# Start-up of the fp32 split kernel: input loads, first weight unit on the tensor engine, and the input's squares

A Trainium2 kernel in raw Bass, reviewed for correctness before it was run.

## The reference

~~~python
import jax, jax.numpy as jnp
from jax import lax
import numpy as np
D_MODEL = 1024
BATCH = 1
SEQ = 512
DEPTH = 1
DEC_BATCH = 1
DEC_SEQ = 32
PAST_LEN = 512
CHUNK = 64
MIX_WIDTH = D_MODEL
WIDTH_A = MIX_WIDTH // 2
WIDTH_B = MIX_WIDTH - WIDTH_A
IN_COLS = 3 * WIDTH_A + 2 * WIDTH_B
CONV_A = 3
CONV_B = 31
N_KEYS = 128
N_EXPERTS = N_KEYS * N_KEYS
PEER_HEADS = 8
PEER_TOPK = 16
D_KEY = 128
PEER_BLOCK = 128
EPS = 1e-6
kernel_name = 'hymba_style_conv_hybrid_peer_stream_step'
def rmsnorm(x, g):
    xf = x.astype(jnp.float32)
    y = xf * lax.rsqrt(jnp.mean(xf * xf, axis=-1, keepdims=True) + EPS)
    return (y * g.astype(jnp.float32)).astype(x.dtype)
def layernorm(x, g, b):
    xf = x.astype(jnp.float32)
    mu = jnp.mean(xf, axis=-1, keepdims=True)
    xc = xf - mu
    y = xc * lax.rsqrt(jnp.mean(xc * xc, axis=-1, keepdims=True) + EPS)
    return (y * g.astype(jnp.float32) + b.astype(jnp.float32)).astype(x.dtype)
def causal_dwconv(hist, x, w):
    k = w.shape[0]
    xp = jnp.concatenate([hist.astype(x.dtype), x], axis=1)
    y = lax.conv_general_dilated(xp, w[:, None, :].astype(x.dtype), window_strides=(1,), padding='VALID',
                                 dimension_numbers=('NWC', 'WIO', 'NWC'), feature_group_count=x.shape[-1])
    return y, xp[:, -(k - 1):]
def token_mixers(xn, hist_a, hist_b, w_in, conv_a_w, conv_b_w, conv_b_b, conv_norm_g, conv_norm_b,
                 out_norm_a_g, out_norm_b_g, w_out):
    proj = jnp.einsum('bld,de->ble', xn, w_in)
    h_a, c_a, b_a, v_b, g_b = jnp.split(
        proj, [WIDTH_A, 2 * WIDTH_A, 3 * WIDTH_A, 3 * WIDTH_A + WIDTH_B], axis=-1)
    conv_out_a, new_a = causal_dwconv(hist_a, c_a * h_a, conv_a_w)
    y_a = rmsnorm(b_a * conv_out_a, out_norm_a_g)
    glu = v_b * jax.nn.sigmoid(g_b)
    conv_out_b, new_b = causal_dwconv(hist_b, glu, conv_b_w)
    z = jax.nn.silu(layernorm(conv_out_b + conv_b_b.astype(glu.dtype), conv_norm_g, conv_norm_b))
    y_b = rmsnorm(z, out_norm_b_g)
    y = jnp.einsum('ble,ed->bld', jnp.concatenate([y_a, y_b], axis=-1), w_out)
    return y, new_a, new_b
def peer_tokens(xt, w_q, sub_keys, u_experts, v_experts):
    q = jnp.einsum('td,de->te', xt, w_q).reshape(xt.shape[0], PEER_HEADS, 2, D_KEY)
    s = jnp.einsum('thpc,hpkc->thpk', q, sub_keys).astype(jnp.float32)
    s1, i1 = lax.top_k(s[:, :, 0], PEER_TOPK)
    s2, i2 = lax.top_k(s[:, :, 1], PEER_TOPK)
    cand = (s1[..., :, None] + s2[..., None, :]).reshape(xt.shape[0], PEER_HEADS, PEER_TOPK * PEER_TOPK)
    top_s, j = lax.top_k(cand, PEER_TOPK)
    e = (jnp.take_along_axis(i1, j // PEER_TOPK, axis=-1) * N_KEYS
         + jnp.take_along_axis(i2, j % PEER_TOPK, axis=-1))
    gate = jax.nn.softmax(top_s, axis=-1).astype(xt.dtype)
    u = jnp.take(u_experts, e, axis=0)
    v = jnp.take(v_experts, e, axis=0)
    act = jax.nn.gelu(jnp.einsum('td,thkd->thk', xt, u), approximate=False)
    return jnp.einsum('thk,thkd->td', gate * act, v)
def peer(xn, w_q, sub_keys, u_experts, v_experts):
    n, l, d = xn.shape
    t = n * l
    xt = xn.reshape(t, d)
    fn = lambda blk: peer_tokens(blk, w_q, sub_keys, u_experts, v_experts)
    if t % PEER_BLOCK == 0 and t > PEER_BLOCK:
        out = lax.map(fn, xt.reshape(t // PEER_BLOCK, PEER_BLOCK, d)).reshape(t, d)
    else:
        out = fn(xt)
    return out.reshape(n, l, d)
def trunk(x, hist_a, hist_b, norm_mix_g, w_in, conv_a_w, conv_b_w, conv_b_b, conv_norm_g, conv_norm_b,
          out_norm_a_g, out_norm_b_g, w_out, norm_ffn_g, w_q, sub_keys, u_experts, v_experts, final_norm_g):
    new_a, new_b = [], []
    for layer in range(DEPTH):
        y, ha, hb = token_mixers(rmsnorm(x, norm_mix_g[layer]), hist_a[layer], hist_b[layer], w_in[layer],
                                 conv_a_w[layer], conv_b_w[layer], conv_b_b[layer], conv_norm_g[layer],
                                 conv_norm_b[layer], out_norm_a_g[layer], out_norm_b_g[layer], w_out[layer])
        h = x + y
        x = h + peer(rmsnorm(h, norm_ffn_g[layer]), w_q[layer], sub_keys[layer], u_experts[layer], v_experts[layer])
        new_a.append(ha)
        new_b.append(hb)
    return rmsnorm(x, final_norm_g), jnp.stack(new_a), jnp.stack(new_b)
def setup_inputs(seed: int = 0) -> dict:
    key = jax.random.key(seed)
    ks = jax.random.split(key, 20)
    f32 = jnp.float32
    def nrm(k, shape, scale):
        return jax.random.normal(k, shape, f32) * scale
    def gain(k, shape):
        return 1.0 + 0.05 * jax.random.normal(k, shape, f32)
    return {
        'x_prompt': nrm(ks[0], (BATCH, SEQ, D_MODEL), 1.0),
        'x_sample': nrm(ks[1], (DEC_BATCH, DEC_SEQ, D_MODEL), 1.0),
        'cache_conv_a': nrm(ks[2], (DEPTH, DEC_BATCH, CONV_A - 1, WIDTH_A), 1.0),
        'cache_conv_b': nrm(ks[3], (DEPTH, DEC_BATCH, CONV_B - 1, WIDTH_B), 1.0),
        'norm_mix_g': gain(ks[4], (DEPTH, D_MODEL)),
        'w_in': nrm(ks[5], (DEPTH, D_MODEL, IN_COLS), D_MODEL ** -0.5),
        'conv_a_w': nrm(ks[6], (DEPTH, CONV_A, WIDTH_A), CONV_A ** -0.5),
        'conv_b_w': nrm(ks[7], (DEPTH, CONV_B, WIDTH_B), CONV_B ** -0.5),
        'conv_b_b': nrm(ks[8], (DEPTH, WIDTH_B), 0.02),
        'conv_norm_g': gain(ks[9], (DEPTH, WIDTH_B)),
        'conv_norm_b': nrm(ks[10], (DEPTH, WIDTH_B), 0.02),
        'out_norm_a_g': gain(ks[11], (DEPTH, WIDTH_A)),
        'out_norm_b_g': gain(ks[12], (DEPTH, WIDTH_B)),
        'w_out': nrm(ks[13], (DEPTH, MIX_WIDTH, D_MODEL), MIX_WIDTH ** -0.5),
        'norm_ffn_g': gain(ks[14], (DEPTH, D_MODEL)),
        'w_q': nrm(ks[15], (DEPTH, D_MODEL, PEER_HEADS * 2 * D_KEY), D_MODEL ** -0.5),
        'sub_keys': nrm(ks[16], (DEPTH, PEER_HEADS, 2, N_KEYS, D_KEY), D_KEY ** -0.5),
        'u_experts': nrm(ks[17], (DEPTH, N_EXPERTS, D_MODEL), D_MODEL ** -0.5),
        'v_experts': nrm(ks[18], (DEPTH, N_EXPERTS, D_MODEL), PEER_HEADS ** -0.5),
        'final_norm_g': gain(ks[19], (D_MODEL,)),
    }
def reference(x_prompt, x_sample, cache_conv_a, cache_conv_b, norm_mix_g, w_in, conv_a_w, conv_b_w, conv_b_b,
              conv_norm_g, conv_norm_b, out_norm_a_g, out_norm_b_g, w_out, norm_ffn_g, w_q, sub_keys,
              u_experts, v_experts, final_norm_g):
    zeros_a = jnp.zeros((DEPTH, x_prompt.shape[0], CONV_A - 1, WIDTH_A), x_prompt.dtype)
    zeros_b = jnp.zeros((DEPTH, x_prompt.shape[0], CONV_B - 1, WIDTH_B), x_prompt.dtype)
    y_prompt, conv_a_prompt, conv_b_prompt = trunk(
        x_prompt, zeros_a, zeros_b, norm_mix_g, w_in, conv_a_w, conv_b_w, conv_b_b, conv_norm_g, conv_norm_b,
        out_norm_a_g, out_norm_b_g, w_out, norm_ffn_g, w_q, sub_keys, u_experts, v_experts, final_norm_g)
    y_sample, conv_a_sample, conv_b_sample = trunk(
        x_sample, cache_conv_a, cache_conv_b, norm_mix_g, w_in, conv_a_w, conv_b_w, conv_b_b, conv_norm_g,
        conv_norm_b, out_norm_a_g, out_norm_b_g, w_out, norm_ffn_g, w_q, sub_keys, u_experts, v_experts,
        final_norm_g)
    return (y_prompt, y_sample, conv_a_prompt, conv_b_prompt, conv_a_sample, conv_b_sample)
_drawn_inputs = setup_inputs
def setup_inputs(seed=0):
    import zlib
    import numpy as np
    out = dict(_drawn_inputs(seed))
    spreads = {}
    factors = {'conv_norm_b': 3.316}
    for name, (base, spread) in spreads.items():
        noise = np.random.default_rng([zlib.crc32(name.encode()), seed]).standard_normal(out[name].shape)
        drawn = base * np.exp(spread * noise) if base else spread * noise
        out[name] = __import__('jax').numpy.asarray(drawn.astype(out[name].dtype))
    for name, factor in factors.items():
        out[name] = (out[name] * factor).astype(out[name].dtype)
    return out
~~~

## The kernel before

This version passed the check below.

Parts that the change does not touch are left out, as marked.

~~~python
from contextlib import ExitStack
import concourse.bass as bass
from concourse import mybir
F32 = mybir.dt.float32
F32R = mybir.dt.float32r
U32 = mybir.dt.uint32
I32 = mybir.dt.int32
F16 = mybir.dt.float16
ALU = mybir.AluOpType
ACT = mybir.ActivationFunctionType
AX_X = mybir.AxisListType.X
P = 128
D = 1024
KC = D // P
T_PROMPT, T_SAMPLE = 512, 32
T = T_PROMPT + T_SAMPLE
HALF = T // 2
WIDTH = 512
WC = WIDTH // P
TAPS_A, TAPS_B = 3, 31
HIST_A, HIST_B = TAPS_A - 1, TAPS_B - 1
PAD_A = 2 * HIST_A + T
PAD_B = 2 * HIST_B + T
HEADS, TOPK, NKEYS = 8, 16, 128
TILES = (T + P - 1) // P
EPS = 1e-6
POOL_Y = 3
Y_PIECES = ((POOL_Y, 5), (0, 2), (5, 7), (2, POOL_Y), (7, KC))
POOL_SQ = 3
SQ_X = KC - POOL_SQ
SQ_H = SQ_X + 3 * WC
SQ_Y = SQ_H + KC + 2
XQ = 4
RING = 4
N_IN, N_OUT, N_Q = 5 * WC, KC, 2 * HEADS
N_U = NKEYS
N_V = NKEYS
GROUP = 8
GROUPS = N_V // GROUP
QUARTER = 4
OUTPUTS = 2 * KC
FIRST_OUT = N_IN
FIRST_Q = FIRST_OUT + N_OUT
FIRST_U = FIRST_Q + N_Q
FIRST_V = FIRST_U + N_U
N_UNITS = FIRST_V + N_V
GATE_UP = 2.0 ** 14
GATHERED = 128
DENSE = T - GATHERED
DHALF = DENSE // 2
TILE_AT = tuple(t * P for t in range(TILES - 1)) + (DENSE,)
DTILES = TILES - 1
GT = 32
GTS = DENSE // GT
BATCH = 4
BATCHES = GT // BATCH
U_BEFORE = 14
U_AFTER = N_U // RING - U_BEFORE - GTS
LOW_LAP = FIRST_V // RING
SLOTS = HEADS * TOPK
ROWS_RING = 8
EARLY_HEADS = 1
DOTS_A_HEAD = 5
DOTS_A_GROUP = 6
DOTS_EARLY = (HEADS - EARLY_HEADS) * DOTS_A_HEAD
DOTS_BEFORE = DOTS_EARLY + GTS * DOTS_A_GROUP
FIRST_SUM, LAST_SUM = 3, N_V - 8
AHEAD = 3
# ... lines 69 to 77 left out
PARAMS = {}
N_PARAMS = 0
# ... lines 80 to 84 left out
CACHE_A = WC * 2 * HIST_A
N_CACHE = CACHE_A + WC * 2 * HIST_B
def build(nc, stream, x_t, params, sub_keys, u_rows, v_rows, final_g, y_t, y_rows, caches):
    gates_dram = nc.dram_tensor("gates_dram", (GTS, P, NKEYS, GT), F32, kind="Internal").ap()
    acts_dram = nc.dram_tensor("acts_dram", (N_U, P, DENSE), F32, kind="Internal").ap()
    with ExitStack() as ctx:
        def sb_in(stack, name, shape, dt=F32):
            return stack.enter_context(nc.sbuf_tensor(name, shape, dt))
        def sb(name, shape, dt=F32):
            return sb_in(ctx, name, shape, dt)
        def sem(name):
            return ctx.enter_context(nc.semaphore(name))
# ... lines 97 to 166 left out
        prod_hi = sb_in(values, "prod_hi", [P, RING, DENSE], F32R)
        prod_lo = sb_in(values, "prod_lo", [P, RING, DENSE], F32R)
        values.close()
        y_sb, gain_rows = y_all[:, :, 0:DENSE], y_all[:, :, DENSE:T]
        sq_f, y_rows_sb = sq_all[:, :, 0:DENSE], sq_all[:, :, DENSE:T]
        ps_unit = ctx.enter_context(nc.psum_tensor("ps_unit", [P, 4, 512], F32))
        ps_misc = ctx.enter_context(nc.psum_tensor("ps_misc", [P, 4, 512], F32))
        params_in = sem("params_in")
        x_in = [sem(f"x_in{q}") for q in range(XQ)]
        keys_in = sem("keys_in")
        raw_in = [sem(f"raw_in{s}") for s in range(RING)]
        hi_made = sem("hi_made")
        lo_made = sem("lo_made")
        low_made = sem("low_made")
        unit_done = sem("unit_done")
        act_took = sem("act_took")
        dve_took = sem("dve_took")
        consts_made = sem("consts_made")
        iota_made = sem("iota_made")
        ident_made = sem("ident_made")
        sq_made = sem("sq_made")
        x_sq_made = sem("x_sq_made")
        out_half_done = sem("out_half_done")
        late_out_done = sem("late_out_done")
        hid_made = sem("hid_made")
        sum_done = sem("sum_done")
        std_made = sem("std_made")
        sq_added = sem("sq_added")
        a_added = sem("a_added")
        silu_added = sem("silu_added")
        rstd_made = sem("rstd_made")
        nrm_made = sem("nrm_made")
        mov_hi_made = sem("mov_hi_made")
        mov_lo_made = sem("mov_lo_made")
        low_odd_made = sem("low_odd_made")
        in_scaled = sem("in_scaled")
        sigmoid_made = sem("sigmoid_made")
        pool_step = sem("pool_step")
        pad_a_made = sem("pad_a_made")
        taps_made = sem("taps_made")
        pads_ready = sem("pads_ready")
        conv_b_made = sem("conv_b_made")
        ya_made = sem("ya_made")
# ... lines 210 to 255 left out
        def halves(ap):
            return ap.rearrange("p (a b) -> p a b", a=2)
        def half(ap, a):
            return ap[:, a * HALF:(a + 1) * HALF]
        def dhalf(ap, a):
# ... lines 261 to 272 left out
        def wait_split(engine, lap, j, by_dve):
            if by_dve:
                engine.wait_ge(low_made, RING * (lap - LOW_LAP) + j + 1)
            else:
                engine.wait_ge(hi_made, RING * lap + j + 1)
                engine.wait_ge(lo_made, RING * lap + j + 1)
        def unit_psum(j):
            return ps_unit[:, 2 * (j % 2):2 * (j % 2) + 2, 0:HALF]
        def sum_psum(pair_of_banks):
            return ps_misc[:, 2 * pair_of_banks:2 * pair_of_banks + 2, 0:HALF]
        def tap_product(c, k):
            at = (k + TAPS_A * (c % 2)) * PAD_A
            return nrm[:].rearrange("p k t -> p (k t)")[:, at:at + HIST_A + T]
        tap_sums = [ps_misc[:, 2 * n:2 * n + 2, :].rearrange("p b n -> p (b n)")[:, 0:HIST_B + T] for n in range(2)]
        def out_psum(q):
            return sum_psum(q - 2) if q in (2, 3) else unit_psum(q)
        @block.sync
        def _(sp):
            def load(lap, j, by_dve=False):
                if not (isinstance(lap, int) and lap == 0):
                    wait_split(sp, lap - 1, j, by_dve)
                src = stream[bass.ds(RING * lap + j, 1)].rearrange("a p n -> p (a n)")
                sp.dma_start(raw[:, j, :], src).then_inc(raw_in[j], 16)
            def load_acts(quarter, s):
                for n in range(RING):
                    sp.wait_ge(act_saved[n], 16 * (quarter + 1))
                acts = acts_dram[bass.ds(QUARTER * quarter, QUARTER)].rearrange("e p t -> p e t")
                sp.dma_start(acts_in[:, s], acts).then_inc(acts_back[s], 16)
            def load_gates(group, s):
                g = gates_dram[:, :, bass.ds(GROUP * group, GROUP), :].rearrange("g p e t -> p g (e t)")
                sp.dma_start(gates_in[:, s].rearrange("p g e t -> p g (e t)"), g).then_inc(gates_back[s], 16)
            sp.dma_start(par[:], params).then_inc(params_in, 16)
            load(0, 0)
            for q in range(XQ):
                part = slice(q * KC // XQ, (q + 1) * KC // XQ)
                sp.dma_start(hid[:, part], x_t[:, part]).then_inc(x_in[q], 16)
            for j in range(1, RING):
                load(0, j)
            first_load = FIRST_V // RING - U_AFTER + 2
            with sp.Fori(1, first_load) as lap:
                for j in range(RING):
                    load(lap, j)
            sp.wait_ge(g_saved[0], 16 * ((GTS + 1) // 2))
            sp.wait_ge(g_saved[1], 16 * (GTS // 2))
            for s in range(2):
                load_gates(s, s)
                for j in range(RING):
                    load(first_load + s, j)
                load_acts(s, s)
            sp.wait_ge(act_took, N_IN + N_Q)
            sp.dma_start(gain_rows, final_g.rearrange("p (k n) -> p k n", k=KC)).then_inc(gain_in, 16)
            for lap in range(first_load + 2, FIRST_V // RING + 2):
                for j in range(RING):
                    load(lap, j, lap > LOW_LAP)
            def value_group(pair_lap, s, gates_too=True):
                group = 2 * pair_lap + s
                for q in range(2):
                    sp.wait_ge(prod_made, GROUP * group + QUARTER * (q + 1))
                    load_acts(2 * group + q + 2, q)
                    if q and gates_too:
# ... lines 333 to 338 left out
            value_group(GROUPS // 2 - 1, 0, gates_too=False)
            sp.wait_ge(y_rows_made, 1)
            sp.dma_start(y_rows.rearrange("p (k n) -> p k n", k=KC), y_rows_sb).then_inc(y_rows_saved, 16)
            sp.wait_ge(y_rows_saved, 16)
            sp.wait_ge(y_saved, 16 * 2 * len(Y_PIECES))
            sp.wait_ge(cache_saved, 16)
        @block.gpsimd
        def _(pool):
# ... lines 347 to 349 left out
            nc.gpsimd.memset(ident[:], 0.0).then_inc(ident_made, 1)
            pool.wait_ge(ident_made, 1)
            nc.gpsimd.affine_select(out=ident[:], in_=ident[:], compare_op=ALU.not_equal, fill=1.0, base=0,
                                    pattern=[[-1, P]], channel_multiplier=1).then_inc(ident_made, 1)
            def split_low(lap, j):
                pool.wait_ge(raw_in[j], 16 * (lap + 1))
                pool.wait_ge(hi_made, RING * lap + j + 1)
                if not (isinstance(lap, int) and lap == 0):
                    pool.wait_ge(unit_done, RING * (lap - 1) + j + 1)
                nc.gpsimd.tensor_tensor(w_lo[:, j, :], raw[:, j, :], w_hi[:, j, :].bitcast(F32),
                                        ALU.subtract).then_inc(lo_made, 1)
            steps = [0]
            def step(ins):
                ins.then_inc(pool_step, 1)
                steps[0] += 1
                pool.wait_ge(pool_step, steps[0])
            def times(out, a, b):
                return nc.gpsimd.tensor_tensor(out, a, b, ALU.mult)
            def plus(out, a, b):
                return nc.gpsimd.tensor_tensor(out, a, b, ALU.add)
            rstd_2 = std[:]
            split_low(0, 0)
            for k in range(KC - POOL_SQ, KC):
                pool.wait_ge(x_in[k * XQ // KC], 16)
                times(sq[:, k], hid[:, k], hid[:, k]).then_inc(x_sq_made, 1)
            split_low(0, 1)
            for u in range(N_IN):
                if u == 0:
                    split_low(0, 2)
                    split_low(0, 3)
                    pool.wait_ge(rstd_made, 1)
                elif 1 < u < N_IN - 1:
                    split_low((u + 2) // RING, (u + 2) % RING)
                if u == 2:
                    step(times(rstd_2, rstd[:], rstd[:]))
                c, part = (u - 2 * WC) // 3, (u - 2 * WC) % 3
                pool.wait_ge(act_took, u + 1)
                if u == 0:
                    continue
                if u < 2 * WC:
                    times(proj[:, u], proj[:, u], rstd[:]).then_inc(in_scaled, 1)
                    continue
                h, cc, b = (proj[:, 2 * WC + 3 * c + n] for n in range(3))
                if part == 1:
                    step(times(h, h, rstd_2))
                    pool.wait_ge(pads_ready, 1)
                    times(pad_a[:, c, HIST_A:HIST_A + T_PROMPT], h[:, 0:T_PROMPT], cc[:, 0:T_PROMPT])
                    times(pad_a[:, c, 2 * HIST_A + T_PROMPT:PAD_A], h[:, T_PROMPT:T],
                          cc[:, T_PROMPT:T]).then_inc(pad_a_made, 1)
                if part == 2:
                    times(b, b, rstd[:]).then_inc(pool_step, 1)
                    pool.wait_ge(taps_made, c + 1)
                    taps = [tap_product(c, k) for k in range(TAPS_A)]
                    plus(taps[0], taps[0], taps[1]).then_inc(pool_step, 1)
                    steps[0] += 2
                    pool.wait_ge(pool_step, steps[0])
                    plus(h[:, 0:T_PROMPT], taps[0][:, 0:T_PROMPT], taps[2][:, 0:T_PROMPT])
                    step(plus(h[:, T_PROMPT:T], taps[0][:, HIST_A + T_PROMPT:], taps[2][:, HIST_A + T_PROMPT:]))
                    times(h, h, b).then_inc(ya_made, 1)
            for u in range(N_IN + 1, FIRST_U):
                if u == FIRST_Q + 2:
                    for a in range(2):
                        if a == 1:
                            split_low(u // RING, u % RING)
                        for k in range(1, KC, 2):
                            pool.wait_ge(mov_hi_made, (2 + a) * KC + k + 1)
                            pool.wait_ge(nrm_made, a * KC + k + 1)
                            nc.gpsimd.tensor_tensor(half(mov_lo[:, k], a), half(nrm[:, k], a),
                                                    half(mov_hi[:, k], a).bitcast(F32),
# ... lines 419 to 421 left out
                if u == FIRST_OUT + RING:
                    for c in range(1, WC):
                        pool.wait_ge(sq_made, SQ_X + 2 * WC + c + 1)
                        ins = plus(sq[:, 0], sq[:, 0], sq[:, c])
                        if c < WC - 1:
                            step(ins)
                    ins.then_inc(silu_added, 1)
            def fetch(n):
                table, s = (u_rows, v_rows)[n // SLOTS], n % SLOTS
                if n >= ROWS_RING:
                    pool.wait_ge(row_used, n - ROWS_RING + 1)
                nc.gpsimd.indirect_dma_start(
                    out=rows[:, n % ROWS_RING, :], out_offset=None, in_=table,
# ... lines 435 to 437 left out
            for u in range(FIRST_U, RING * LOW_LAP):
                split_low(u // RING, u % RING)
                if u == FIRST_U + 6:
                    pool.wait_ge(expert_made, 1)
                    pool.wait_ge(rows_placed, 1)
                while fetched < fetched_by(u):
                    fetch(fetched)
                    fetched += 1
            for n in range(fetched, 2 * SLOTS):
                fetch(n)
            pool.wait_ge(y_gained, POOL_Y)
            for a in range(2):
                pool.wait_ge(rstd_made, 7 + a)
                for k in range(POOL_Y):
                    times(dhalf(y_sb[:, k], a), dhalf(y_sb[:, k], a), dhalf(rstd[:], a)).then_inc(y_made_pool, 1)
        @block.tensor
        def _(pe):
            def unit(lap, j, hi, lo, chunk_ready=None):
                u = RING * lap + j
                pe.wait_ge(hi_made, u + 1)
                pe.wait_ge(lo_made, u + 1)
                out = unit_psum(j)
                for k in range(KC):
                    if chunk_ready:
                        chunk_ready(k)
                    for n, (w, m) in enumerate(((w_hi, hi), (w_hi, lo), (w_lo, hi))):
                        for a in range(2):
                            last = nc.tensor.matmul(out[:, a, :], w[:, j, k * P:(k + 1) * P],
                                                    m[:, k, a * HALF:(a + 1) * HALF],
                                                    start=(k == 0 and n == 0), stop=(k == KC - 1 and n == 2))
                last.then_inc(unit_done, 1)
            def channel_sum(src, ks, chunks, to, n_sq=None):
                for k in ks:
                    if n_sq is not None:
                        pe.wait_ge(sq_made, n_sq + k + 1)
                    for a in range(2):
                        last = nc.tensor.matmul(sum_psum(to)[:, a, :], ones[:], src(k)[:, a * HALF:(a + 1) * HALF],
                                                start=(k == 0), stop=(k == chunks - 1))
                    if k == chunks - 1:
                        last.then_inc(sum_done, 1)
            def total(squares, n, last_made, to, halves_of=(0, 1)):
                for src, last_one in ((squares[:, 0], False), (squares[:, KC - 1], True)):
                    if last_one:
                        pe.wait_ge(*last_made)
                    else:
                        pe.wait_ge(sq_added, n)
                    for a in halves_of:
                        last = nc.tensor.matmul(sum_psum(to)[:, a, :], ones[:], half(src, a),
                                                start=not last_one, stop=last_one)
                last.then_inc(sum_done, 1)
            def x_ready(k):
                pe.wait_ge(mov_hi_made, k + 1)
                pe.wait_ge(mov_lo_made, k + 1)
            def squares_ready(k):
                for at, n, made, src in ((2, POOL_SQ, x_sq_made, sq[:, KC - 1]), (KC - 3, 1, sq_added, sq[:, 0])):
                    if k == at:
                        pe.wait_ge(made, n)
                        for a in range(2):
                            last = nc.tensor.matmul(sum_psum(0)[:, a, :], ones[:], half(src, a),
                                                    start=(k == 2), stop=(k != 2))
                        if k != 2:
                            last.then_inc(sum_done, 1)
            pe.wait_ge(consts_made, 2)
            for j in range(RING):
                if j >= 2:
                    pe.wait_ge(act_took, j - 1)
                unit(0, j, mov_hi, mov_lo, (x_ready, squares_ready, None, None)[j])
            with pe.Fori(1, N_IN // RING) as lap:
                for j in range(RING):
                    pe.wait_ge(act_took, RING * lap + j - 1)
                    unit(lap, j, mov_hi, mov_lo)
            def out_unit(group, n):
                j = n % RING
                ready = KC + group * WC if n == 0 else None
                u = FIRST_OUT + group * WC + n
                pe.wait_ge(hi_made, u + 1)
                pe.wait_ge(lo_made, u + 1)
                for o in range(2):
                    q = KC * group + 2 * n + o
                    if q in (2, 3):
                        pe.wait_ge(std_made, 5 - q)
                    elif q > 3:
                        pe.wait_ge(dve_took, q - 3 if q < 6 else q - 1)
                    out = out_psum(q)
                    for k in range(WC):
                        if ready and o == 0:
                            pe.wait_ge(mov_hi_made, ready + k + 1)
                            pe.wait_ge(mov_lo_made, ready + k + 1)
                        for m, (w, mov) in enumerate(((w_hi, mov_hi), (w_hi, mov_lo), (w_lo, mov_hi))):
                            for a in range(2):
                                at = (WC * o + k) * P
                                last = nc.tensor.matmul(out[:, a, :], w[:, j, at:at + P],
                                                        mov[:, WC * group + k, a * HALF:(a + 1) * HALF],
                                                        start=(k == 0 and m == 0), stop=(k == WC - 1 and m == 2))
                    last.then_inc(unit_done if o else out_half_done, 1)
            pe.wait_ge(conv_b_made, WC)
            channel_sum(lambda c: proj[:, 2 * c], range(WC), WC, 0)
            channel_sum(lambda c: sq[:, c], range(WC), WC, 1, SQ_X + WC - 1)
            pe.wait_ge(a_added, 1)
            pe.wait_ge(sq_made, SQ_X + 2 * WC)
            channel_sum(lambda n: sq[:, (WC, KC - 1)[n]], range(2), 2, 0)
            pe.wait_ge(act_took, N_IN)
# ... lines 540 to 546 left out
            for n in range(WC - 1):
                out_unit(1, n)
            pe.wait_ge(hi_made, FIRST_Q)
            pe.wait_ge(lo_made, FIRST_Q)
            for a in range(2):
                for o in range(2):
                    if a == 0:
                        pe.wait_ge(dve_took, OUTPUTS - 3 + o)
                    for k in range(WC):
                        for m, (w, mov) in enumerate(((w_hi, mov_hi), (w_hi, mov_lo), (w_lo, mov_hi))):
                            at = (WC * o + k) * P
                            last = nc.tensor.matmul(unit_psum(o)[:, a, :], w[:, RING - 1, at:at + P],
                                                    half(mov[:, WC + k], a),
                                                    start=(k == 0 and m == 0), stop=(k == WC - 1 and m == 2))
                    last.then_inc(unit_done if a and o else late_out_done, 1)
            total(sq, 2, (sq_made, SQ_H + KC), 0, (0,))
            total(sq, 3, (sq_made, SQ_H + KC + 2), 0, (1,))
            pe.wait_ge(dve_took, OUTPUTS)
            def first_queries():
                for a in range(2):
                    for j in range(2):
                        if a == 0:
                            pe.wait_ge(hi_made, FIRST_Q + j + 1)
                            pe.wait_ge(lo_made, FIRST_Q + j + 1)
                        for k in range(KC):
                            if j == 0:
                                pe.wait_ge(mov_hi_made, (2 + a) * KC + k + 1)
                                if k % 2:
                                    pe.wait_ge(low_odd_made, (a * KC + k) // 2 + 1)
                                else:
                                    pe.wait_ge(mov_lo_made, 2 * KC + (a * KC + k) // 2 + 1)
                            for m, (w, mov) in enumerate(((w_hi, mov_hi), (w_hi, mov_lo), (w_lo, mov_hi))):
                                last = nc.tensor.matmul(unit_psum(j)[:, a, :], w[:, j, k * P:(k + 1) * P],
                                                        half(mov[:, k], a),
                                                        start=(k == 0 and m == 0), stop=(k == KC - 1 and m == 2))
                        if a == 1:
                            last.then_inc(unit_done, 1)
            def head_scores(head, s):
                pe.wait_ge(act_took, N_IN + 2 * head + 2)
# ... lines 586 to 665 left out
            def value_ready(lap, j):
                wait_split(pe, FIRST_V // RING + lap, j, True)
                pe.wait_ge(prod_lo_made, RING * lap + j + 1)
            def value_chunk(k, j, out, part, first=False, last=False):
                for n, (w, m) in enumerate(((w_hi, prod_hi), (w_hi, prod_lo), (w_lo, prod_hi))):
                    ins = nc.tensor.matmul(out, w[:, j, k * P:(k + 1) * P], m[:, j, part],
                                           start=(first and n == 0), stop=(last and n == 2))
                return ins
            def value_unit(lap, j, first=False, closing=None):
                value_ready(lap, j)
                for k in range(KC):
                    last = value_chunk(k, j, value_psum(k), slice(0, DENSE), first, last=(k == closing))
                last.then_inc(unit_done, 1)
            pe.wait_ge(act_took, N_IN + N_Q + N_U)
            pe.wait_ge(row_used, SLOTS)
# ... lines 681 to 694 left out
            def last_total(a):
                for k, made, n in ((0, sq_added, 4), (KC - 1, sq_made, SQ_Y + KC + a)):
                    pe.wait_ge(made, n)
                    last = nc.tensor.matmul(ps_unit[:, 2 + a, 0:DHALF], ones[:], dhalf(sq_f[:, k], a),
                                            start=(k == 0), stop=(k == KC - 1))
# ... lines 700 to 702 left out
                for j in range(RING):
                    if a == 1 and j == RING - 1:
                        last_total(0)
                    last = value_chunk(KC - 1, j, ps_unit[:, a, 0:DHALF], slice(a * DHALF, (a + 1) * DHALF),
                                       first=(j == 0), last=(j == RING - 1))
                last.then_inc(chunk_done, 1)
            last_total(1)
        @block.scalar
        def _(act):
            def split_high(lap, j):
                lap, j = lap + j // RING, j % RING
                act.wait_ge(raw_in[j], 16 * (lap + 1))
                if not (isinstance(lap, int) and lap == 0):
                    act.wait_ge(unit_done, RING * (lap - 1) + j + 1)
                nc.scalar.activation(w_hi[:, j, :], raw[:, j, :], ACT.Copy).then_inc(hi_made, 1)
            def take(lap, j, out, func=ACT.Copy):
                act.wait_ge(unit_done, RING * lap + j + 1)
                nc.scalar.activation(halves(out), unit_psum(j % RING), func).then_inc(act_took, 1)
            def root(n, to, scale):
                act.wait_ge(sum_done, n)
                nc.scalar.activation(halves(std[:]), sum_psum(to), ACT.Sqrt, bias=eps[:], scale=scale).then_inc(std_made, 1)
            split_high(0, 0)
            act.wait_ge(params_in, 16)
            for k in range(KC):
                act.wait_ge(x_in[k * XQ // KC], 16)
                nc.scalar.activation(mov_hi[:, k], hid[:, k], ACT.Copy,
                                     scale=par_col("mix_g", k)).then_inc(mov_hi_made, 1)
            split_high(0, 1)
            for k in range(KC - POOL_SQ):
                nc.scalar.activation(sq[:, k], hid[:, k], ACT.Square).then_inc(sq_made, 1)
            split_high(0, 2)
            split_high(0, 3)
            take(0, 0, proj[:, 0])
            root(1, 0, 1.0 / D)
            def gates_of(c):
                act.wait_ge(in_scaled, 2 * c + 1)
                nc.scalar.activation(proj[:, 2 * c + 1], proj[:, 2 * c + 1], ACT.Sigmoid).then_inc(sigmoid_made, 1)
            def taps_of(c):
                act.wait_ge(pad_a_made, c + 1)
                for k in range(TAPS_A):
                    last = nc.scalar.activation(tap_product(c, k), pad_a[:, c, k:k + HIST_A + T], ACT.Copy,
                                                scale=par_col("conv_a_w", c * TAPS_A + k))
                last.then_inc(taps_made, 1)
            def squares_a(c):
                act.wait_ge(ya_made, c + 1)
                nc.scalar.activation(sq[:, WC + c], proj[:, 2 * WC + 3 * c], ACT.Square).then_inc(sq_made, 1)
            def group_high(c, src, gain):
                nc.scalar.activation(mov_hi[:, c], src, ACT.Copy, scale=gain).then_inc(mov_hi_made, 1)
            for u in range(N_IN):
                c, part = (u - 2 * WC) // 3, (u - 2 * WC) % 3
# ... lines 753 to 768 left out
            for c in range(WC):
                act.wait_ge(centred, c + 1)
                nc.scalar.activation(sq[:, c], proj[:, 2 * c], ACT.Square).then_inc(sq_made, 1)
            act.wait_ge(ya_made, WC)
            group_high(WC - 1, proj[:, 2 * WC + 3 * (WC - 1)], par_col("out_a_g", WC - 1))
# ... lines 774 to 786 left out
            for c in range(WC):
                act.wait_ge(silu_made, c + 1)
                nc.scalar.activation(sq[:, c], proj[:, 2 * c + 1], ACT.Square).then_inc(sq_made, 1)
            for c in range(WC):
                group_high(WC + c, proj[:, 2 * c + 1], par_col("out_b_g", c))
# ... lines 792 to 796 left out
            for n in range(KC):
                if n in (2, 4):
                    split_high(FIRST_Q // RING, n // 2 - 1)
                if n < KC - 2:
                    act.wait_ge(hid_made, n + 1)
                    nc.scalar.activation(sq[:, n], hid[:, n], ACT.Square).then_inc(sq_made, 1)
            for a in range(2):
                for n in (KC - 2, KC - 1):
                    act.wait_ge(hid_made, n + 2 * a + 1)
                    nc.scalar.activation(half(sq[:, n], a), half(hid[:, n], a), ACT.Square).then_inc(sq_made, 1)
            act.wait_ge(rstd_made, 4)
            for a in range(2):
# ... lines 809 to 900 left out
            def product_high(v):
                act.wait_ge(prod_made, v + 1)
                if v >= RING:
                    act.wait_ge(unit_done, FIRST_V + v - RING + 1)
                nc.scalar.activation(prod_hi[:, v % RING], prod[:, v % 2], ACT.Copy).then_inc(prod_hi_made, 1)
            for lap in range(N_U // RING - U_AFTER, N_U // RING):
                for j in range(RING):
                    u_unit(lap, j)
                    if lap == N_U // RING - 1 and j < AHEAD:
                        product_high(j)
            act.wait_ge(unit_done, FIRST_V)
            for v in range(N_V):
                if v < N_V - 2:
# ... lines 914 to 923 left out
            for k in range(KC - 1):
                act.wait_ge(dve_took, OUTPUTS + k + 1)
                nc.scalar.activation(sq_f[:, k], hid[:, k, 0:DENSE], ACT.Square).then_inc(sq_made, 1)
                if k < POOL_Y:
                    nc.scalar.activation(y_sb[:, k], hid[:, k, 0:DENSE], ACT.Copy,
                                         scale=par_col("final_g", k)).then_inc(y_gained, 1)
            for a in range(2):
                act.wait_ge(late_took, a + 1)
                nc.scalar.activation(dhalf(sq_f[:, KC - 1], a), dhalf(hid[:, KC - 1], a), ACT.Square).then_inc(sq_made, 1)
                act.wait_ge(sum_done, 8 + a)
                nc.scalar.activation(dhalf(std[:], a), ps_unit[:, 2 + a, 0:DHALF], ACT.Sqrt, bias=eps[:],
# ... lines 935 to 944 left out
        def _(dve):
# ... lines 946 to 951 left out
            def settle_for_max():
                settle()
                dve.sem_inc(dve_step, 1)
                count["n"] += 1
            def mov_low(n0, k, src, gain):
                dve.wait_ge(mov_hi_made, n0 + 1)
                nc.vector.scalar_tensor_tensor(out=mov_lo[:, k], in0=src, scalar=gain, in1=mov_hi[:, k].bitcast(F32),
                                               op0=ALU.mult, op1=ALU.subtract).then_inc(mov_lo_made, 1)
            def add_square(squares, k, n_sq=None):
                if n_sq:
                    dve.wait_ge(sq_made, n_sq)
                settle()
                ins = nc.vector.tensor_tensor(squares[:, 0], squares[:, 0], squares[:, k], ALU.add)
                if k == KC - 2:
                    ins.then_inc(sq_added, 1)
                else:
                    step(ins)
            def reciprocal(n, out):
                dve.wait_ge(std_made, n)
                nc.vector.reciprocal(out, std[:]).then_inc(rstd_made, 1)
            dve.wait_ge(params_in, 16)
            nc.vector.memset(pad_a[:, :, 0:HIST_A], 0.0)
            nc.vector.memset(pad_b[:, :, 0:HIST_B], 0.0)
            nc.vector.tensor_copy(pad_a[:, :, HIST_A + T_PROMPT:2 * HIST_A + T_PROMPT],
                                  par_col("hist_a", 0, WC * HIST_A).rearrange("p (c n) -> p c n", c=WC))
            nc.vector.tensor_copy(pad_b[:, :, HIST_B + T_PROMPT:2 * HIST_B + T_PROMPT],
                                  par_col("hist_b", 0, WC * HIST_B).rearrange("p (c n) -> p c n", c=WC)
                                  ).then_inc(pads_ready, 1)
            for k in range(KC):
                dve.wait_ge(x_in[k * XQ // KC], 16)
                mov_low(k, k, hid[:, k], par_col("mix_g", k))
            for k in range(1, KC - 1):
                if k < SQ_X:
                    dve.wait_ge(sq_made, k + 1)
                else:
                    dve.wait_ge(x_sq_made, k + 1 - SQ_X)
                add_square(sq, k)
            reciprocal(1, rstd[:])
            dve.wait_ge(pads_ready, 1)
            def conv_b(c):
                n = HIST_B + T
                def tap(k, at=0, m=n):
                    return pad_b[:, c, at + k:at + k + m], par_col("conv_b_w", c * TAPS_B + k)
                step(nc.vector.tensor_scalar(tap_sums[0], *tap(0), par_col("conv_b_b", c), ALU.mult, ALU.add))
                step(nc.vector.tensor_scalar(tap_sums[1], *tap(1), None, ALU.mult))
                for k in range(2, TAPS_B - 1):
                    x, w = tap(k)
                    dve.wait_ge(dve_step, count["n"] - 1)
                    step(nc.vector.scalar_tensor_tensor(out=tap_sums[k % 2], in0=x, scalar=w, in1=tap_sums[k % 2],
                                                        op0=ALU.mult, op1=ALU.add))
                dve.wait_ge(dve_step, count["n"] - 1)
                pieces = ((0, 0, T_PROMPT), (T_PROMPT + HIST_B, T_PROMPT, T_SAMPLE))
                for at, to, m in pieces:
                    x, w = tap(TAPS_B - 1, at, m)
                    last = nc.vector.scalar_tensor_tensor(out=proj[:, 2 * c, to:to + m], in0=x, scalar=w,
                                                          in1=tap_sums[0][:, at:at + m], op0=ALU.mult, op1=ALU.add)
                step(last)
                settle()
# ... lines 1010 to 1036 left out
            for c in range(1, WC - 1):
                dve.wait_ge(sq_made, SQ_X + c + 1)
                ins = nc.vector.tensor_tensor(sq[:, WC], sq[:, WC], sq[:, WC + c], ALU.add)
                if c < WC - 2:
# ... lines 1041 to 1051 left out
            def add_output(q, factor):
                n = FIRST_OUT + q // 2
                if q % 2:
                    dve.wait_ge(unit_done, n + 1)
                else:
                    dve.wait_ge(out_half_done, q // 2 + 1)
                k = q % KC
                nc.vector.tensor_tensor(halves(part[q % 2]), out_psum(q), halves(factor), ALU.mult).then_inc(dve_took, 1)
                dve.wait_ge(dve_took, q + 1)
                ins = nc.vector.tensor_tensor(hid[:, k], hid[:, k], part[q % 2], ALU.add)
# ... lines 1062 to 1127 left out
            LOWEST = -3.0e38
# ... lines 1129 to 1373 left out
def kernel(x_prompt, x_sample, cache_conv_a, cache_conv_b, norm_mix_g, w_in, conv_a_w, conv_b_w, conv_b_b,
# ... lines 1375 to 1406 left out
    ins = [nc.dram_tensor(name, a.shape, mybir.dt.from_np(a.dtype), kind="ExternalInput").ap()
           for name, a in arrays.items()]
    y_t = nc.dram_tensor("y_t", (P, KC, DENSE), F32, kind="ExternalOutput").ap()
    y_rows = nc.dram_tensor("y_rows", (GATHERED, D), F32, kind="ExternalOutput").ap()
    caches = nc.dram_tensor("caches", (P, N_CACHE), F32, kind="ExternalOutput").ap()
# ... lines 1412 to 1420 left out
~~~

## The change

The change shortens the time before the first matmuls. The parameters are loaded from the scalar engine's queue, and the input arrives in eight single-chunk DMAs, each with its own semaphore, the first of them ahead of the first weight unit. The first unit's products with the high weight half run as each chunk of the high and low input halves appears, and the products with the low weight half follow, so that unit no longer waits for the Pool split at its start. All eight input squares move to the scalar engine, which frees Pool for the weight splits and removes one semaphore.

~~~diff
--- before.py
+++ after.py
@@ -25,13 +25,12 @@
 TILES = (T + P - 1) // P
 EPS = 1e-6
 POOL_Y = 3
 Y_PIECES = ((POOL_Y, 5), (0, 2), (5, 7), (2, POOL_Y), (7, KC))
-POOL_SQ = 3
-SQ_X = KC - POOL_SQ
+SQ_X = KC
 SQ_H = SQ_X + 3 * WC
 SQ_Y = SQ_H + KC + 2
-XQ = 4
+XQ = KC
 RING = 4
 N_IN, N_OUT, N_Q = 5 * WC, KC, 2 * HEADS
 N_U = NKEYS
 N_V = NKEYS
@@ -184,9 +183,8 @@
         consts_made = sem("consts_made")
         iota_made = sem("iota_made")
         ident_made = sem("ident_made")
         sq_made = sem("sq_made")
-        x_sq_made = sem("x_sq_made")
         out_half_done = sem("out_half_done")
         late_out_done = sem("late_out_done")
         hid_made = sem("hid_made")
         sum_done = sem("sum_done")
@@ -300,13 +298,14 @@
                 sp.dma_start(acts_in[:, s], acts).then_inc(acts_back[s], 16)
             def load_gates(group, s):
                 g = gates_dram[:, :, bass.ds(GROUP * group, GROUP), :].rearrange("g p e t -> p g (e t)")
                 sp.dma_start(gates_in[:, s].rearrange("p g e t -> p g (e t)"), g).then_inc(gates_back[s], 16)
-            sp.dma_start(par[:], params).then_inc(params_in, 16)
+            def load_x(k):
+                sp.dma_start(hid[:, k], x_t[:, k]).then_inc(x_in[k], 16)
+            load_x(0)
             load(0, 0)
-            for q in range(XQ):
-                part = slice(q * KC // XQ, (q + 1) * KC // XQ)
-                sp.dma_start(hid[:, part], x_t[:, part]).then_inc(x_in[q], 16)
+            for k in range(1, KC):
+                load_x(k)
             for j in range(1, RING):
                 load(0, j)
             first_load = FIRST_V // RING - U_AFTER + 2
             with sp.Fori(1, first_load) as lap:
@@ -368,11 +367,8 @@
             def plus(out, a, b):
                 return nc.gpsimd.tensor_tensor(out, a, b, ALU.add)
             rstd_2 = std[:]
             split_low(0, 0)
-            for k in range(KC - POOL_SQ, KC):
-                pool.wait_ge(x_in[k * XQ // KC], 16)
-                times(sq[:, k], hid[:, k], hid[:, k]).then_inc(x_sq_made, 1)
             split_low(0, 1)
             for u in range(N_IN):
                 if u == 0:
                     split_low(0, 2)
@@ -484,25 +480,37 @@
                     for a in halves_of:
                         last = nc.tensor.matmul(sum_psum(to)[:, a, :], ones[:], half(src, a),
                                                 start=not last_one, stop=last_one)
                 last.then_inc(sum_done, 1)
-            def x_ready(k):
-                pe.wait_ge(mov_hi_made, k + 1)
-                pe.wait_ge(mov_lo_made, k + 1)
+            def first_unit():
+                pe.wait_ge(hi_made, 1)
+                for k in range(KC):
+                    for n, (m, made) in enumerate(((mov_hi, mov_hi_made), (mov_lo, mov_lo_made))):
+                        pe.wait_ge(made, k + 1)
+                        for a in range(2):
+                            nc.tensor.matmul(unit_psum(0)[:, a, :], w_hi[:, 0, k * P:(k + 1) * P], half(m[:, k], a),
+                                             start=(k == 0 and n == 0), stop=False)
+                pe.wait_ge(lo_made, 1)
+                for k in range(KC):
+                    for a in range(2):
+                        last = nc.tensor.matmul(unit_psum(0)[:, a, :], w_lo[:, 0, k * P:(k + 1) * P],
+                                                half(mov_hi[:, k], a), start=False, stop=(k == KC - 1))
+                last.then_inc(unit_done, 1)
             def squares_ready(k):
-                for at, n, made, src in ((2, POOL_SQ, x_sq_made, sq[:, KC - 1]), (KC - 3, 1, sq_added, sq[:, 0])):
+                for at, n, made, src in ((2, KC, sq_made, sq[:, KC - 1]), (KC - 3, 1, sq_added, sq[:, 0])):
                     if k == at:
                         pe.wait_ge(made, n)
                         for a in range(2):
                             last = nc.tensor.matmul(sum_psum(0)[:, a, :], ones[:], half(src, a),
                                                     start=(k == 2), stop=(k != 2))
                         if k != 2:
                             last.then_inc(sum_done, 1)
             pe.wait_ge(consts_made, 2)
-            for j in range(RING):
+            first_unit()
+            for j in range(1, RING):
                 if j >= 2:
                     pe.wait_ge(act_took, j - 1)
-                unit(0, j, mov_hi, mov_lo, (x_ready, squares_ready, None, None)[j])
+                unit(0, j, mov_hi, mov_lo, squares_ready if j == 1 else None)
             with pe.Fori(1, N_IN // RING) as lap:
                 for j in range(RING):
                     pe.wait_ge(act_took, RING * lap + j - 1)
                     unit(lap, j, mov_hi, mov_lo)
@@ -720,16 +728,18 @@
                 nc.scalar.activation(halves(out), unit_psum(j % RING), func).then_inc(act_took, 1)
             def root(n, to, scale):
                 act.wait_ge(sum_done, n)
                 nc.scalar.activation(halves(std[:]), sum_psum(to), ACT.Sqrt, bias=eps[:], scale=scale).then_inc(std_made, 1)
-            split_high(0, 0)
+            act.dma_start(par[:], params).then_inc(params_in, 16)
             act.wait_ge(params_in, 16)
             for k in range(KC):
+                if k == 1:
+                    split_high(0, 0)
                 act.wait_ge(x_in[k * XQ // KC], 16)
                 nc.scalar.activation(mov_hi[:, k], hid[:, k], ACT.Copy,
                                      scale=par_col("mix_g", k)).then_inc(mov_hi_made, 1)
             split_high(0, 1)
-            for k in range(KC - POOL_SQ):
+            for k in range(KC):
                 nc.scalar.activation(sq[:, k], hid[:, k], ACT.Square).then_inc(sq_made, 1)
             split_high(0, 2)
             split_high(0, 3)
             take(0, 0, proj[:, 0])
@@ -980,13 +990,9 @@
             for k in range(KC):
                 dve.wait_ge(x_in[k * XQ // KC], 16)
                 mov_low(k, k, hid[:, k], par_col("mix_g", k))
             for k in range(1, KC - 1):
-                if k < SQ_X:
-                    dve.wait_ge(sq_made, k + 1)
-                else:
-                    dve.wait_ge(x_sq_made, k + 1 - SQ_X)
-                add_square(sq, k)
+                add_square(sq, k, k + 1)
             reciprocal(1, rstd[:])
             dve.wait_ge(pads_ready, 1)
             def conv_b(c):
                 n = HIST_B + T
~~~

## The check

The check is the build for the chip, then a run in the instruction-level simulator with its race detector on. The run must end, and the outputs must be finite and agree with the reference within bounds. The ways it can end:

A. it passes
B. a data race: two accesses to the same memory (SBUF, PSUM or DRAM) that nothing orders, a PSUM bank conflict among them
C. a semaphore race: a wait that different increments can meet, or an increment or clear that is not ordered with a wait and can change what the wait sees
D. deadlock or hang: instructions wait on each other for ever, whether the build finds the cycle, the simulator stops, or the run times out
E. NaN or inf turns up in an output or on the way
F. wrong values: finite, but they differ from the reference by more than the check allows
G. a read of memory that was never written or still holds another tile's data, or an access out of bounds
H. the build refuses the kernel: no space, an operand or instruction that the hardware rules do not allow, or a check of the builder such as low-precision accumulation
I. the chip stops the program with an error

## The review, before the run

**Deadlock at start-up.** ACT issues the `par` DMA, waits `params_in`, then waits `x_in[0]` and makes `mov_hi[:, 0]`. It then runs `split_high(0, 0)`, which needs only `raw_in[0]`. SP issues `load_x(0)`, `load(0, 0)`, `load_x(1..7)` and `load(0, 1..3)`, and nothing blocks any of these. ACT's eight squares come before `take(0, 0)`, so `sq_made` reaches 8 without help from PE.

PE's `first_unit` needs `hi_made` 1, `mov_hi_made` and `mov_lo_made` up to 8, then `lo_made` 1. Pool's `split_low(0, 0)` gives the last of these after `hi_made` 1. Unit 1 needs `hi_made` 2, `lo_made` 2, `sq_made` 8 and `sq_added` 1. DVE's `sq_added` needs `sq_made` 7. Only then does ACT's `root(1, 0, ...)` need `sum_done` 1. Pool's wait on `rstd_made` comes after all four lap-0 splits. No cycle.

**Counts of `sq_made`.** ACT now increments it 8 times for the input, and `SQ_X = KC` is 8. Later waits are relative: `SQ_X + c + 1`, `SQ_X + 2 * WC`, `SQ_H + KC`, `SQ_Y + KC + a`. They move by 3 together with the increments. `add_square(sq, k, k + 1)` for k = 1..6 waits for 2..7, exactly the squares it reads. `squares_ready` waits for `KC` = 8 before reading `sq[:, KC - 1]`. Chunks 0..6 are summed into `sq[:, 0]` and chunk 7 is added by PE, so each square counts once.

**Input semaphores.** With `XQ = KC`, `x_in[k * XQ // KC]` is `x_in[k]`. Each gets 16 from one DMA, so no partial completion of another transfer can satisfy the wait. `params_in` still has one producer, now on another queue. The shown first readers of `par` on ACT and DVE wait for 16.

**PSUM of the first unit.** `unit_psum(0)` is banks 0 and 1 of `ps_unit`, one per half. Each bank gets one `start`, at k = 0 with the high moving half, then 22 accumulating matmuls, then `stop` at k = 7 of the low-weight loop. That is 24 per bank, as before. All three products appear once per chunk. The squares go to `ps_misc`, a different bank pair. Unit 1 uses banks 2 and 3; unit 2 waits `act_took` 1 before overwriting banks 0 and 1.

**Operand ordering in `first_unit`.** Each high or low chunk is waited for separately. `w_lo[:, 0]` is read only after `pe.wait_ge(lo_made, 1)`. By then all `mov_hi` chunks have been waited for. `unit_done` is on the last matmul, so later rewrites of `w_hi[:, 0]` and `w_lo[:, 0]` come after every read. Later units reuse the moving halves that this unit has already waited for.

**Reuse of `sq` and `hid`.** ACT rewrites `sq[:, 7]` in `squares_a(3)`, after `root(1, ...)` waited `sum_done` 1, so PE's read has ended. Pool no longer reads `hid`. ACT's squares follow its own `x_in` waits. DVE's first writes to `hid`, in `add_output`, come after waits on later units and on `sq_made` above 8. DVE uses `tap_sums` in `ps_misc` only after `reciprocal(1, ...)`, hence after ACT read `sum_psum(0)`.

**Build.** `hid[:, k]` and `x_t[:, k]` are both [128, T]. Three more semaphores in net should fit in the 256 on the core, of which some are reserved. Issuing a plain load from ACT is allowed; the skill's DMA page lists SP and ACT as the hardware-generated queues. A leftover use of `POOL_SQ`, `x_sq_made` or `x_ready` in the omitted lines would be a Python error, but none is visible.

**Numerics.** Only the order of summation changes, plus ACT's `Square` for three chunks that Pool multiplied. The top-k selection could flip on a near tie, a risk the earlier version carried too.

Least trust: `first_unit` together with `squares_ready`, where the order of PE's waits changed most. Every wait there has a producer that comes earlier.

A 92%, B 2%, C 1%, D 1%, E 0.5%, F 2%, G 0.5%, H 1%, I 0%.

Forecast: A

## The result

The version passed the check. It also gave the right result on a Trainium2 chip.

## Which parts matter

Each of these was run through the same check:

- the change without its part at lines 188 to 308 (from `x_sq_made = sem("x_sq_made")`) of the kernel before: failed with a data race ("RaceCondition: Single-core race (core 0) / WRITE(par) without proper synchronization with prior op WRITE(par) that updates params_in to 16, but this WRITE only waited on params_in >= 0. Both are SDMA packets (numbered per (queue, engine) ring, over the whole run, in the order their producers registered them): prior is packets on HWDGE queue of SP (qSPDynamicHW) engines 0,1,2,3,4,5,6,7,8,9,10,11,12,13,14,15 (#0 on engine 0); current is packets on HWDGE queue of Activation (qActDynamicHW) engines 0,1,2,3,4,5,6,7,8,9,10,11,12,13,14,15 (#0 on engine 0): diff")

## Why

**The parameter load.** The change adds `act.dma_start(par[:], params).then_inc(params_in, 16)` on ACT and deletes the same transfer on SP. The run without the part at lines 188 to 308 keeps the SP transfer, so `par` is written from two queues. It failed with a data race: `WRITE(par) without proper synchronization with prior op WRITE(par)`, SP's packets against Activation's. The two writes carry the same bytes, but nothing orders them: the later one `only waited on params_in >= 0`. Both also raise `params_in` by 16. The Trainium skill's DMA page warns that two transfers in flight on one semaphore can fill each other's count, so `wait_ge(params_in, 16)` would no longer prove that either had fully landed. In the finished version ACT's DMA is the only writer in the printed code, and the shown waits for 16 on ACT and DVE follow from it.

**The input chunks.** `load_x(k)` fills `hid[:, k]` and raises `x_in[k]`. With `XQ = KC`, the waits on `x_in[k * XQ // KC]` become waits on `x_in[k]`. Each semaphore has one transfer and one target of 16. Had `XQ` stayed 4, `load_x(4)` would have indexed past the list of semaphores (not run).

**The squares.** ACT makes all eight and raises `sq_made` to 8. DVE's `add_square(sq, k, k + 1)` for k = 1 to 6 waits for 2 to 7 and sums chunks 0 to 6 into `sq[:, 0]`. PE reads `sq[:, KC - 1]` after `sq_made` 8 and `sq[:, 0]` after `sq_added` 1, so each square is counted once. `SQ_X = KC` raises the later thresholds built on it by three, as many as the new increments. With `SQ_X` left at 5, later waits such as `SQ_X + c + 1` would be met three squares early (not run).

**The first unit.** `first_unit` waits on `hi_made` 1 and then, chunk by chunk, on `mov_hi_made` and `mov_lo_made`. It reads `w_lo[:, 0]` only after `pe.wait_ge(lo_made, 1)`. Without that line, the next wait on `lo_made` is in unit 1, after the reads (not run).

Each of the two banks gets 16 matmuls with the high weight half and 8 with the low, 24 as before. The only start is at `k == 0 and n == 0`. A start on the `mov_lo` matmul too would have overwritten the first product (not run). `unit_done` sits on the last matmul, so ACT's `take(0, 0, ...)` and later rewrites of that weight slot follow every read.

**Progress.** PE's first unit waits on ACT's `split_high(0, 0)` and `mov_hi`, DVE's `mov_low` and Pool's `split_low(0, 0)`. None of these waits on PE in lap 0. ACT's squares precede `take(0, 0, proj[:, 0])`, ACT's first wait on `unit_done`. DVE's adds precede its `reciprocal(1, rstd[:])`, which follows ACT's `root(1, 0, ...)`.

**What is not settled.** One part was left out on its own. It also held the removal of `x_sq_made` and the reordered SP loads, but the message names `par` and `params_in`, so it speaks only to the duplicated load. The other places rest on reading and on the whole version passing. No timing is shown, so the gain at start-up is not established.

## On a chip

The version gave the right result on a Trainium2 chip, which agrees with the simulator's pass. How the new order of DMAs and matmuls changes the time, and whether other arrival orders of the transfers were met there, is shown by no run. Independence from arrival order rests on the waits in the code.

## The review in hindsight

The forecast was right. The steps that decided it were the count of `sq_made` (eight increments against `SQ_X = KC`, with later thresholds moving by three) and the per-chunk waits in `first_unit`, with `lo_made` ahead of that unit's reads of `w_lo[:, 0]`.

One point was thin rather than wrong. The review put the least trust in `first_unit` together with `squares_ready`, which no run shown tests separately. On what raises `params_in` it said: "`params_in` still has one producer, now on another queue." That statement is correct, and the run with a part left out shows how much hangs on it: keeping the SP line gives two unordered writes of `par` and a data race. The review did not say that the new ACT line is safe only because the SP line is gone, nor what would happen with both.

## What to carry to other kernels

When a DMA moves to another engine's queue, check that the old issue is deleted: two copies of one load into one tensor that nothing orders are a write-write race even when they carry the same bytes, as the run with the SP line kept showed. Then check that no two transfers on one completion semaphore can be in flight at once, unless its readers wait for the sum of them all. When work that raises a counting semaphore moves between engines, recount every later threshold built on that count.
